# A change to a kernel

A Trainium2 kernel in raw Bass. Each change is traced through the code before it is run; then its result is given, and at the end why.

## The inputs

From the reference program:

~~~python
D_MODEL = 1024
BATCH = 1
SEQ = 256
DEPTH = 2
N_A_LAYERS = DEPTH // 2
N_B_LAYERS = DEPTH - N_A_LAYERS
MLSTM_HEADS = 4
MLSTM_INNER = 2 * D_MODEL
MLSTM_HEAD_DIM = MLSTM_INNER // MLSTM_HEADS
CONV_WIDTH = 4
MLSTM_CHUNK = 128
ATTN_HEADS = 16
ATTN_HEAD_DIM = D_MODEL // ATTN_HEADS
MOBA_BLOCK = 256
MOBA_TOPK = 3
MOBA_QCHUNK = 32
N_EXPERTS = 16
N_GROUPS = 4
EXPERTS_PER_GROUP = N_EXPERTS // N_GROUPS
MOE_TOPK = 2
D_FF_EXPERT = 512
MOE_ROW_BLOCK = 256
DEEPNORM_ALPHA = (2.0 * DEPTH) ** 0.25
DEEPNORM_BETA = (8.0 * DEPTH) ** -0.25
LN_EPS = 1e-5
N_MOD_PER_LAYER = 6
D_FF = 2816
FFN_RESID = 0.5
EPS = 1e-6
GM_WIDTH = 512
GM_GROUPS = 4
GM_GROUP_DIM = GM_WIDTH // GM_GROUPS
GM_CHUNK = 128
MLA_HEADS = 8
MLA_Q_RANK = 384
MLA_KV_RANK = 256
MLA_NOPE = 64
MLA_ROPE = 32
MLA_QK_DIM = MLA_NOPE + MLA_ROPE
MLA_V = 64
MLA_WIDTH = MLA_HEADS * MLA_V
ROPE_THETA = 10000.0
Q_BLOCK = 128
SSD_HEADS = 8
SSD_HEAD_DIM = 64
SSD_INNER = SSD_HEADS * SSD_HEAD_DIM
SSD_GROUPS = 2
def setup_inputs(seed=0):
    out = dict(first_inputs(seed))
    for name, value in second_inputs(seed + 1).items():
        if name != "x":
            out[name + "_2"] = value
    return out
def setup_inputs(seed=0):
    import zlib
    import numpy as np
    out = dict(_drawn_inputs(seed))
    spreads = {}
    factors = {'a_gn_g': 8.0,
     'a_skip': 8.0,
     'gm_v_norm_2': 7.39,
     'mla_q_norm_2': 8.0,
     'mla_kv_norm_2': 5.56,
     'mla_q_gain_2': 8.0,
     'mla_k_gain_2': 8.0,
     'ssd_conv_b_2': 3.019}
    for name, (base, spread) in spreads.items():
        noise = np.random.default_rng([zlib.crc32(name.encode()), seed]).standard_normal(out[name].shape)
        drawn = base * np.exp(spread * noise) if base else spread * noise
        out[name] = __import__('jax').numpy.asarray(drawn.astype(out[name].dtype))
    for name, factor in factors.items():
        out[name] = (out[name] * factor).astype(out[name].dtype)
    return out
~~~

## The kernel

This version passes the check below. Parts that the changes do not touch are left out, as marked.

~~~python
from contextlib import ExitStack
import numpy as np
import concourse.bass as bass
from concourse import mybir
F32 = mybir.dt.float32
F32R = mybir.dt.float32r
I32 = mybir.dt.int32
ALU = mybir.AluOpType
ACT = mybir.ActivationFunctionType
AX = mybir.AxisListType
P = 128
T = 256
TT = T // P
D = 1024
DC = D // P
# ... lines 16 to 27 left out
AH = 16
AD = D // AH
# ... lines 30 to 66 left out
PAIRS = NE // 2
PAIR_UNITS = 6
PAIR_LOOP = (1, PAIRS // 2 - 1)
PAIR_STEPS = ("g", "u", "xg0", "xg1", "hT", "S", "d0", "d1")
LAST_STEPS = ("g", "u", "hT", "S", "d0", "d1")
# ... lines 72 to 77 stand in the diff
    [("conv_b", 16), ("gn_g", 16), ("skip", 16), ("ffn1", 16), ("mix", 16), ("ffn2", 16), ("gmv", 8), ("ssdn", 8),
     ("qn", 6)],
    [("conv_w2", 64), ("conv_b2", 16)],
]
SOURCES = {"b_ada": "b_ada", "c": "c", "kvn": "mla_kv_norm_2", "ln_g": "ln_g", "ln_b": "ln_b", "conv_w": "a_conv_w",
           "conv_b": "a_conv_b", "gn_g": "a_gn_g", "skip": "a_skip", "ffn1": "ffn1_norm_2", "mix": "mix_norm_2",
# ... lines 84 to 87 left out
        self.sem, self.seen = sem, {}
    def upto(self, who, n=1):
        self.seen[who] = self.seen.get(who, 0) + n
        return self.seen[who]
def build(nc, A, out):
    ctx = ExitStack()
    with ctx:
        def sb(name, shape, dt=F32):
            return ctx.enter_context(nc.sbuf_tensor(name, shape, dt))
        def sem(name):
            return ctx.enter_context(nc.semaphore(name))
        wring = sb("wring", [P, WSLOTS, WCOLS])
        X = sb("X", [P, DC, T])
        H = sb("H", [P, DC, T])
        with nc.sbuf_tensor("H2", [P, DC, T], F32) as H2:
            pass
        x_hi = sb("x_hi", [P, DC, T])
        with nc.sbuf_tensor("ada_parts", [P, DC * T], F32) as ada_parts:
            pass
        x_lo = sb("x_lo", [P, DC, T])
        with nc.sbuf_tensor("SQ", [P, DC, T], F32) as SQ:
# ... lines 109 to 142 left out
        with nc.sbuf_tensor("arena", [P, 18904], F32) as arena:
            pass
        with ExitStack() as overlay:
            def part(name, shape):
                return overlay.enter_context(nc.sbuf_tensor(name, shape, F32))
            part("before_y", [P, 5120])
            y_hi, y_lo = (part(name, [P, 4, T]) for name in ("y_hi", "y_lo"))
            part("before_w", [P, 8216 - 7168])
# ... lines 151 to 156 stand in the diff
        w_hi = sb("w_hi", [P, 2, 3, DC * HB])
        w_lo = sb("w_lo", [P, 2, 3, DC * HB])
        h_hi = sb("h_hi", [P, DC, T])
# ... lines 160 to 185 left out
        def mod(layer, s, which, k):
            i = ((layer * 2 + s) * 3 + which) * DC + k
# ... lines 188 to 204 left out
        h_ready = Signal(sem("h_ready"))
        h2_ready = Signal(sem("h2_ready"))
# ... lines 207 to 231 left out
        w_hi_ready, w_lo_ready = ([sem(f"{name}_{part}_ready") for name in ("gate", "up", "down")]
                                  for part in ("hi", "lo"))
        hid_ready = sem("hid_ready")
# ... lines 235 to 241 stand in the diff
        gated_ready = sem("gated_ready")
        over_summed = sem("over_summed")
        flagged = sem("flagged")
# ... lines 245 to 274 left out
        freed = []
# ... lines 276 to 278 left out
        def full(name):
            k = uses[name]
            return bank_full[k % 4], k // 4 + 1
        def drained(name):
            k = uses[name]
            return bank_drained[k % 4], k // 4 + 1
# ... lines 285 to 308 left out
        split = {}
        def raw_tile(phase, q):
            _, tag, k, cols, m = split[phase][1][q]
# ... lines 312 to 321 stand in the diff
                                                 ("xbc", "xbc0", 512, range(4)), ("xbc", "xbc1", 512 + SH, range(4, 8)),
                                                 ("u", "u", GMW, range(4)), ("z", "z", SI, range(4))) for m in ms]
            split[f"mix{l}"] = first, tiles
            first += len(tiles)
            tiles = []
            for n in range(NB):
                tiles += [(f"m{l}.g{n}.{m}", f"m{l}.g{n}.{m // 4}", DC, 512, m % 4) for m in range(DC)]
                tiles += [(f"m{l}.br{n}.{m}", f"m{l}.br{n}", 4, D, m) for m in range(DC)]
            tiles += [(f"m{l}.o{m}", f"m{l}.o{m // 4}", DC, 512, m % 4) for m in range(DC)]
            split[f"merge{l}"] = first, tiles
            first += len(tiles)
# ... lines 333 to 348 left out
        hm = H2[:, 0:DHC, :]
        hsq = H2[:, DHC:2 * DHC, :]
# ... lines 351 to 367 left out
        oa = view(6144, DC, T)
# ... lines 369 to 387 left out
        QT, KT = H, SQ
# ... lines 389 to 398 left out
        def _(pe):
# ... lines 400 to 408 left out
            def weights(tag, wait=True):
                u = len(tags)
                tags.append(tag)
                freed.append(None)
                if wait:
                    pe.wait_ge(w_landed[u % WSLOTS], 48 * (u // WSLOTS + 1))
                return wring[:, u % WSLOTS, :]
            def used_by(name):
                freed[-1] = full(name)
            def product(name, w, rhs, fresh=None, part=P):
                b = fill(name)
                n = w.shape[1]
                for k in range(n):
                    if fresh is not None:
                        pe.wait_ge(fresh.sem, fresh.upto("pe"))
                    last = mm(b[0:part, 0:T], w[:, k, :], rhs[:, k, :], start=(k == 0), stop=(k == n - 1))
                filled(name, last)
            def part_product(phase, q, hi, lo, fresh=False):
                first, tiles = split[phase]
                name, _, n, _, _ = tiles[q]
# ... lines 429 to 435 stand in the diff
                            ready = x_lo_ready if i else x_hi_ready
                            pe.wait_ge(ready.sem, ready.upto("pe"))
                        last = mm(b[:, 0:T], w[:, k, :].bitcast(F32R), x[:, k, :].bitcast(F32R),
# ... lines 439 to 445 stand in the diff
                    if fresh is not None:
                        pe.wait_ge(fresh.sem, fresh.upto("pe"))
                    if moved is not None:
                        pe.wait_ge(*drained(f"{moved}{k}"))
                    last = mm(b[:, 0:T], ones[:, :], src[:, k, :], start=(k == 0), stop=(k == n - 1))
# ... lines 451 to 466 left out
            def ada_unit(n):
                w = weights(f"ada{n}")[:, 0:DC * 512].rearrange("p (k n) -> p k n", k=DC)
# ... lines 469 to 474 left out
                used_by(f"ada{n}")
# ... lines 476 to 492 left out
            h_ready.upto("pe", DC)
            for n in range(2 * DI // 512):
                weights(f"a_w_in{n}", wait=False)
                split_by("w_in", 4 * n + 3)
                for m in range(4 * n, 4 * n + 4):
                    part_product("w_in", m, x_hi, sq_lo, m == 0)
# ... lines 499 to 592 left out
            def layer_norm(tag, y=None):
                column_sums(f"{tag}.mean", X, DC, None if y else sum_ready, y)
                column_sums(f"{tag}.var", SQ, DC, squared)
            def rms_norm(tag):
                column_sums(f"{tag}.ms", SQ, DC, squared)
            def swiglu(tag):
# ... lines 599 to 601 left out
                def up(i, j, fresh=False):
# ... lines 603 to 605 left out
                    for g in range(2):
                        for n, (w, x) in enumerate(((w_hi, h_hi), (w_lo, h_hi), (w_hi, h_lo))):
                            if n < 2:
                                pe.wait_ge((w_hi_ready, w_lo_ready)[n][g], i * BODY + (d0 + j + 1))
                            for c in range(DC):
                                if fresh and g == 0 and n != 1:
                                    part = h_lo_ready if n else h_hi_ready
                                    pe.wait_ge(part.sem, part.upto("pe"))
# ... lines 614 to 646 left out
            def routing(l):
                b = fill(f"logits{l}")
                for i in range(TT):
                    for k in range(DC):
                        if i == 0:
                            pe.wait_ge(h_ready.sem, h_ready.upto("pe"))
# ... lines 653 to 676 left out
            def moe(l):
# ... lines 678 to 688 left out
                def unit(i, odd, n, k, cols):
# ... lines 690 to 704 left out
                def pair(i, odd):
                    first, last_pair = (isinstance(i, int) and 2 * i + odd == p for p in (0, PAIRS - 1))
                    for n in range(2):
                        pe.wait_ge(*(drained(names[n]) if first else pair_drained(l, i, odd - 1, f"xg{n}")))
# ... lines 709 to 726 left out
                    w = [unit(i, odd, 4 + e, FE // P, D) for e in range(2)]
# ... lines 728 to 732 left out
                    for m in range(DC):
                        if last_pair and m and m % 2 == 0:
                            last.then_inc(part_scattered, 1)
                        last = mm(ysum(m), ye[:, m * P:(m + 1) * P], S_e, start=first and m % 2 == 0,
# ... lines 737 to 739 left out
                for p in range(PAIRS):
# ... lines 741 to 743 left out
                    for n in range(PAIR_UNITS):
                        tags.append(f"moe{l}.{p}.{n}")
                        freed.append(pair_full(l, i, odd, ("g", "u", "d1")[n // 2]))
# ... lines 747 to 751 left out
            def general(l, last_uses):
# ... lines 753 to 767 left out
                with pe.Fori(0, NE) as e:
                    pe.wait_ge(over_landed[l], e * 48 + 48)
                    for n in range(blocks):
                        for g in range(2):
                            for k in range(DC):
                                last = mm(bank[1][:, g * T:(g + 1) * T], w[g][:, k, n * HB:(n + 1) * HB], H[:, k, :],
# ... lines 774 to 805 left out
                    if it >= 3:
                        values(it - 3)
            layer_norm("ln00", "y0.")
# ... lines 809 to 818 stand in the diff
                                last = mm(b[:, :], H2[:, k, i * P:(i + 1) * P], w[:, k, :],
                                          start=(k == 0), stop=(k == DC - 1))
# ... lines 821 to 829 stand in the diff
            for n in range(2):
                for i in range(TT):
                    pe.wait_ge(*drained(f"bv{n}.{i}"))
            attention("moba", AH, lambda h: qa[64 * (h % 2):64 * (h % 2) + 64, h // 2, :],
# ... lines 834 to 846 stand in the diff
            layer_norm("ln11")
            for l in range(DEPTH):
                rms_norm(f"f1{l}")
# ... lines 850 to 852 left out
                def unit(tag, k, n):
                    return weights(t + tag)[:, 0:k * n].rearrange("p (k n) -> p k n", k=k)
                def token_major(name, i, w, src, n):
                    b = fill(name)
                    for k in range(w.shape[1]):
                        last = mm(b[:, 0:n], src[:, k, i * P:(i + 1) * P], w[:, k, :],
                                  start=(k == 0), stop=(k == w.shape[1] - 1))
                    filled(name, last)
                weights(f"{t}cq", wait=False)
                for m in range(QR // P):
                    part_product(f"mix{l}", m, x_hi, x_lo, m == 0)
                split_by(f"mix{l}", 2)
                w = unit("ckv", DC, KVR + ROPE)
                for m in range(KVR // P):
                    part_product(f"mix{l}", 3 + m, x_hi, x_lo)
                for i in range(TT):
                    token_major(f"{t}kr{i}", i, w[:, :, KVR:KVR + ROPE], H, ROPE)
                used_by(f"{t}kr1")
                weights(f"{t}xbc0", wait=False)
                for m in range(4):
                    part_product(f"mix{l}", 5 + m, x_hi, x_lo)
                split_by(f"mix{l}", 8)
# ... lines 875 to 880 left out
                w = unit("xbc1", DC, 512 + SH)
                for m in range(4):
                    part_product(f"mix{l}", 9 + m, x_hi, x_lo)
                b = fill(f"{t}dt")
                for i in range(TT):
                    for k in range(DC):
                        last = mm(b[:, i * SH:(i + 1) * SH], H[:, k, i * P:(i + 1) * P], w[:, k, 512:512 + SH],
                                  start=(k == 0), stop=(k == DC - 1))
                filled(f"{t}dt", last)
                used_by(f"{t}dt")
                w = unit("uq", QR // P, MH * QK)
# ... lines 892 to 895 left out
                used_by(f"{t}q1.1")
                w = unit("ukv", KVR // P, MH * (NOPE + MV))
# ... lines 898 to 901 left out
                used_by(f"{t}kv1.1")
# ... lines 903 to 906 left out
                weights(f"{t}u", wait=False)
                for m in range(4):
                    part_product(f"mix{l}", 13 + m, x_hi, x_lo)
                split_by(f"mix{l}", 16)
                w = unit("v", DC, GMW)
                for i in range(TT):
                    token_major(f"{t}v{i}", i, w, H, GMW)
                used_by(f"{t}v1")
                for name, src in (("qT", Qt), ("kT", Kt)):
                    pe.wait_ge(qkrot_ready.sem, qkrot_ready.upto("pe"))
                    for c in range(MH // 2):
                        b = fill(f"{t}{name}{c}")
                        for h in range(2):
                            for i in range(TT):
                                o = h * T + i * P
                                last = nc.tensor.transpose(b[0:QK, o:o + P], src[:, i, 2 * c + h, :], ident[:, :])
                        filled(f"{t}{name}{c}", last)
                weights(f"{t}z", wait=False)
                for m in range(4):
                    part_product(f"mix{l}", 17 + m, x_hi, x_lo)
                split_by(f"mix{l}", 20)
# ... lines 928 to 975 left out
                for n in range(NB):
                    for hf in range(2):
                        weights(f"{t}g{n}.{hf}", wait=False)
# ... lines 979 to 982 left out
                    weights(f"{t}br{n}", wait=False)
# ... lines 984 to 988 left out
                for hf in range(2):
                    weights(f"{t}o{hf}", wait=False)
# ... lines 991 to 1006 left out
        def _(act):
            f = nc.scalar.activation
            def evac(name, dst, src=None, func=ACT.Copy, last=True, **kw):
                act.wait_ge(*full(name))
# ... lines 1011 to 1032 left out
            def high(phase, q):
                first, tiles = split[phase]
                if q >= len(tiles):
                    return
                u = tags.index(tiles[q][1])
                act.wait_ge(w_landed[u % WSLOTS], 48 * (u // WSLOTS + 1))
                bufs = 2 if "mix" in phase else WBUFS
                if q >= bufs:
                    act.wait_ge(*full(tiles[q - bufs][0]))
                f(part_tile(0, phase, q).bitcast(F32R), raw_tile(phase, q), ACT.Copy).then_inc(wt_hi_ready, 1)
            for k in range(DC):
                act.wait_ge(h_ready.sem, h_ready.upto("act"))
                f(x_hi[:, k, :].bitcast(F32R), H[:, k, :], ACT.Copy).then_inc(x_hi_ready.sem, 1)
            for q in range(WBUFS):
                high("w_in", q)
            act.wait_ge(pad_cleared.sem, pad_cleared.upto("act"))
            for n in range(2 * DIC):
                if n < DIC:
                    evac(f"w_in{n}", xm[:, n, PAD:PAD + T])
                else:
                    evac(f"w_in{n}", sz[:, n - DIC, :], func=ACT.Silu)
                high("w_in", n + WBUFS)
# ... lines 1055 to 1096 left out
            def squares(fresh, moved=None):
                for k in range(DC):
                    if moved is None:
                        act.wait_ge(fresh.sem, fresh.upto("act"))
# ... lines 1101 to 1107 stand in the diff
                    for k in range(DC):
# ... lines 1109 to 1114 stand in the diff
            def routing(l):
                act.wait_ge(*drained(f"logits{l}"))
                f(sm[:, 32:64], sm[:, 32:64], ACT.Exp).then_inc(router_exp.sem, 1)
# ... lines 1118 to 1120 left out
            def moe(l):
                for n in range(2):
                    evac(f"xg{l}.{n}", XG[:, 4 * n:4 * n + 4, :].rearrange("p k s -> p (k s)"), bank_of(f"xg{l}.{n}")[:, :])
                def move(i, odd, step, dst, func=ACT.Copy):
# ... lines 1125 to 1136 left out
                with act.If(flag > 0):
                    act.wait_ge(over_filled[l], 1)
                    f(gT, bank[0][0:NE, 0:T], ACT.Copy).then_inc(over_moved[l], 1)
                    for e in range(0, NE, 2):
                        act.wait_ge(over_filled[l], e // 2 + 2)
                        f(gbc[:, e:e + 2, :].rearrange("p a t -> p (a t)"), bank[0][:, :], ACT.Copy) \
# ... lines 1143 to 1147 left out
            def swiglu(tag, n):
                k0, d0, u0 = uses[f"{tag}.0"], n * STEPS, tags.index(f"{tag}.0")
                def high(i, j, part):
                    u = u0 + j
                    act.wait_ge(w_landed[u % WSLOTS], i * 48 + 48 * (u // WSLOTS + 1))
                    f(w_hi[:, j % 2, part, :].bitcast(F32R), wring[:, u % WSLOTS, part * DC * HB:(part + 1) * DC * HB],
                      ACT.Copy).then_inc(w_hi_ready[part], 1)
                def step(i, j, ahead=2):
# ... lines 1156 to 1158 left out
                    if ahead == 2:
                        for part in range(2):
                            high(i, j + 2, part)
                    if ahead >= 1:
                        if not (isinstance(i, int) and i == j == 0):
                            act.wait_ge(down_done.sem, i * BODY + (d0 + j))
                        high(i, j + 1, 2)
                high(0, 0, 0)
                for k in range(DC):
                    act.wait_ge(h_ffn_ready.sem, h_ffn_ready.upto("act"))
                    f(h_hi[:, k, :].bitcast(F32R), H[:, k, :], ACT.Copy).then_inc(h_hi_ready.sem, 1)
                    if k == 3:
                        high(0, 0, 1)
                high(0, 1, 0)
                high(0, 1, 1)
                high(0, 0, 2)
# ... lines 1175 to 1200 left out
            layer_norm("ln00", [(H, h_ready)])
            routing(0)
            moe(0)
            act.wait_ge(rope_in.sem, rope_in.upto("act"))
# ... lines 1205 to 1219 stand in the diff
            layer_norm("ln11", [(X, x_ready)])
            for l in range(DEPTH):
                rms_norm(f"f1{l}")
# ... lines 1223 to 1225 left out
                high(f"mix{l}", 0)
                for k in range(DC):
                    act.wait_ge(h_mix_ready.sem, h_mix_ready.upto("act"))
                    f(x_hi[:, k, :].bitcast(F32R), H[:, k, :], ACT.Copy).then_inc(x_hi_ready.sem, 1)
                high(f"mix{l}", 1)
                for m in range(3):
                    high(f"mix{l}", m + 2)
                    evac(f"{t}cq{m}", cq[:, m, :], last=False)
                    evac(f"{t}cq{m}", SQ[:, m, :], func=ACT.Square)
                for m in range(2):
                    high(f"mix{l}", m + 5)
# ... lines 1237 to 1241 left out
                for m in range(4):
                    high(f"mix{l}", m + 7)
# ... lines 1244 to 1246 left out
                for m in range(4, 8):
                    high(f"mix{l}", m + 7)
# ... lines 1249 to 1254 left out
                for n, src in enumerate((Qt, Kt)):
# ... lines 1256 to 1267 left out
                    f(qksq, src.rearrange("p i h d -> p (i h d)"), ACT.Square).then_inc(qkss_ready.sem, 1)
                    if n:
                        for m in range(2):
                            high(f"mix{l}", m + 15)
# ... lines 1272 to 1275 left out
                for m in range(2, 4):
                    high(f"mix{l}", m + 15)
# ... lines 1278 to 1293 left out
                for m in range(4):
                    high(f"mix{l}", m + 19)
# ... lines 1296 to 1299 left out
                for h in range(SH):
                    act.wait_ge(*full(f"{t}ss{h}"))
# ... lines 1302 to 1313 left out
                for n in range(NB):
                    for m in range(DC):
# ... lines 1316 to 1318 left out
                        if m == 0:
# ... lines 1320 to 1326 left out
                            if n:
                                act.wait_ge(*full(f"{t}br{n - 1}.{DC - 1}"))
                            f(y_hi[:, :, :].bitcast(F32R), (yA, yB, yC)[n], ACT.Copy).then_inc(y_hi_ready.sem, 1)
                    for m in range(DC):
                        high(f"merge{l}", q + WBUFS)
                        q += 1
                        if n == NB - 1:
                            act.wait_ge(merged_ready.sem, merged_ready.upto("act"))
                            f(x_hi[:, m, :].bitcast(F32R), merged[:, m, :], ACT.Copy).then_inc(x_hi_ready.sem, 1)
                for m in range(DC):
                    high(f"merge{l}", q + WBUFS)
# ... lines 1338 to 1344 left out
        def _(dve):
# ... lines 1346 to 1358 left out
            def table(t):
                n = sum(m for _, m in TABLE[t])
                dve.wait_ge(*full(f"table{t}"))
                moved(f"table{t}", v.tensor_copy(pcol[:, t, 0:n], bank_of(f"table{t}")[:, 0:n]))
            table(0)
            def ada(n):
                dve.wait_ge(*full(f"adaT{n}"))
                src = bank_of(f"adaT{n}")[:, :].rearrange("p (m g c) -> p m g c", m=4, g=4)[:, :, :, 0]
                moved(f"adaT{n}", v.tensor_reduce(mods[:, 4 * n:4 * n + 4], src, AX.X, ALU.add))
            def finish_ada(n0, n1):
# ... lines 1369 to 1373 left out
                for g in range(0, 4 * ADA_UNITS, 3 * DC):
                    first, end = max(g + DC, c0), min(g + 3 * DC, c1)
                    if first < end:
                        last = ts(mods[:, first:end], mods[:, first:end], 1.0, None, ALU.add)
                link(last)
            def modulate(dst, layer, s, ready):
                for k in range(DC):
                    ts(dst[:, k, :], X[:, k, :], mod(layer, s, 1, k), mod(layer, s, 0, k), ALU.mult, ALU.add) \
                        .then_inc(ready.sem, 1)
            for n in range(ADA_FIRST):
                if n == 1:
                    for kk in range(DC // 2):
                        dve.wait_ge(*full(f"x{kk}"))
# ... lines 1387 to 1393 left out
            def scale_residual():
                dve.wait_ge(h_ready.sem, h_ready.upto("dve", DC))
                link(ts(X[:, :, :], X[:, :, :], ALPHA, None, ALU.mult))
            def low(phase, q):
                first, tiles = split[phase]
                if q < len(tiles):
# ... lines 1400 to 1408 stand in the diff
            for q in range(WBUFS):
                low("w_in", q)
            scale_residual()
# ... lines 1412 to 1417 left out
            def conv(src, dst, m, taps):
                link(ts(dst[:, m, :], src[:, m, 0:T], taps[0], None, ALU.mult))
                for j in range(1, CONV):
                    ins = stt(dst[:, m, :], src[:, m, j:j + T], taps[j], dst[:, m, :], ALU.mult, ALU.add)
# ... lines 1422 to 1424 left out
            for n in range(2 * DIC // 4):
                for m in range(4 * n, 4 * n + 4):
                    if m < DIC:
                        dve.wait_ge(*drained(f"w_in{m}"))
                        conv(xm, xc, m, [vec("conv_w", j * DIC + m) for j in range(CONV)])
                    low("w_in", m + WBUFS)
# ... lines 1431 to 1435 left out
            def log1p_exp(e, u, d, z):
                dve.wait_ge(aexp_ready.sem, aexp_ready.upto("dve"))
                link(ts(u, e, 1.0, None, ALU.add))
                link(ts(d, u, 1.0, None, ALU.subtract))
# ... lines 1440 to 1453 left out
            link(stt(lrow[1], lrow[1], 0.0, lrow[2], ALU.min, ALU.subtract))
            link(v.tensor_tensor_scan(lrow[4], lrow[6], lrow[1], 0.0, ALU.mult, ALU.add))
            tt(lrow[3], lrow[0], lrow[4], ALU.subtract).then_inc(stab_ready.sem, 1)
# ... lines 1457 to 1460 left out
            def mlstm_num(h):
                dve.wait_ge(*full(f"den{h}"))
# ... lines 1463 to 1468 left out
                for a in range(2):
                    name = f"num{h}.{a}"
                    dve.wait_ge(*full(name))
                    moved(name, tt(hm[:, 2 * a:2 * a + 2, :], bank_of(name)[:, :].rearrange("p (a t) -> p a t", a=2),
                                   rows(den_s, 2), ALU.mult))
                dve.wait_ge(*full(f"gmean{h}"))
# ... lines 1475 to 1489 left out
            for h in range(NH):
# ... lines 1491 to 1496 left out
                for i in range(TT):
                    dve.wait_ge(*full(f"v{h}.{i}"))
# ... lines 1499 to 1501 left out
                dve.wait_ge(*full(f"mbc{h}"))
# ... lines 1503 to 1506 left out
                dve.wait_ge(*full(f"mS{h}"))
                dve.wait_ge(wexp_ready.sem, wexp_ready.upto("dve"))
                b = bank_of(f"mS{h}")
                stt(Pm[h % 2][:, 0, :], b[:, 0:T], DH ** -0.5, W[:, 0, :], ALU.mult, ALU.mult)
# ... lines 1511 to 1517 stand in the diff
                b = pcol[:, t, r + (layer * 2 + s) * DC:r + (layer * 2 + s + 1) * DC]
                for n, (_, shift, scale, _) in enumerate(outs):
# ... lines 1520 to 1523 left out
                for n, (_, shift, scale, _) in enumerate(outs):
                    link(tt(lnv[:, 2 * n + 1, :], lnv[:, 2 * n + 1, :], mods[:, shift:shift + DC], ALU.add))
                for m in range(DC):
                    if y:
# ... lines 1528 to 1533 stand in the diff
                        else:
                            dve.wait_ge(scattered, PAIRS * (layer + 1))
                        stt(X[:, m, :], ysum(m), mod(layer, s, 2, m), X[:, m, :], ALU.mult, ALU.add) \
                            .then_inc(sum_ready.sem, 1)
                dve.wait_ge(*full(f"{tag}.mean"))
# ... lines 1539 to 1544 left out
                if not outs:
# ... lines 1546 to 1548 left out
                    return
                for n, (dst, _, _, ready) in enumerate(outs):
                    for m in range(DC):
# ... lines 1552 to 1557 stand in the diff
                link(last)
                for m in range(DC):
                    last = ts(X[:, m, :], X[:, m, :], lnv[:, 5, m:m + 1], None, ALU.add)
                link(last)
            def modulation(layer, s):
                return (layer * 2 + s) * 3 * DC, ((layer * 2 + s) * 3 + 1) * DC
            def rms_norm(tag, gain, l, ready):
                dve.wait_ge(*drained(f"{tag}.ms"))
                link(v.reciprocal(nrm[:, 0, :], nrm[:, 0, :]))
                for k in range(DC):
                    stt(H[:, k, :], X[:, k, :], vec(gain, l * DC + k), nrm[:, 0, :], ALU.mult, ALU.mult) \
                        .then_inc(ready.sem, 1)
                dve.wait_ge(ready.sem, ready.upto("dve", DC))
            def routing(l):
# ... lines 1572 to 1575 left out
                dve.wait_ge(*full(f"logits{l}"))
                b = bank_of(f"logits{l}")[:, 0:TT * NE].rearrange("p (n m) -> p n m", n=TT)
                link(v.tensor_reduce(top, b, AX.X, ALU.max))
                moved(f"logits{l}", tt(e, b, each(top, NE), ALU.subtract))
# ... lines 1580 to 1610 left out
                dve.wait_ge(*full(f"rank{l}"))
# ... lines 1612 to 1623 left out
            def moe(l):
# ... lines 1625 to 1630 left out
                dve.wait_ge(*full(f"over{l}"))
# ... lines 1632 to 1634 left out
                def pair(i, odd):
                    last_pair = isinstance(i, int) and 2 * i + odd == PAIRS - 1
                    if not last_pair:
                        first = isinstance(i, int) and 2 * i + odd == 0
                        dve.wait_ge(*(full(f"xg{l}.1") if first else pair_full(l, i, odd - 1, "xg1")))
# ... lines 1640 to 1665 left out
            def swiglu(tag, n):
                k0, d0, u0 = uses[f"{tag}.0"], n * STEPS, tags.index(f"{tag}.0")
                def low(i, j, part):
                    dve.wait_ge(w_hi_ready[part], i * BODY + (d0 + j + 1))
                    tt(w_lo[:, j % 2, part, :].bitcast(F32R),
                       wring[:, (u0 + j) % WSLOTS, part * DC * HB:(part + 1) * DC * HB], w_hi[:, j % 2, part, :],
                       ALU.subtract).then_inc(w_lo_ready[part], 1)
                def step(i, j, ahead=2):
# ... lines 1674 to 1681 left out
                    tt(hid_lo[:, j % 2, :].bitcast(F32R), hid[:, :], hid_hi[:, j % 2, :], ALU.subtract) \
                        .then_inc(hid_ready, 1)
                    if ahead == 2:
                        for part in range(2):
                            low(i, j + 2, part)
                    if ahead >= 1:
                        low(i, j + 1, 2)
                low(0, 0, 0)
                for k in range(DC):
                    dve.wait_ge(h_hi_ready.sem, h_hi_ready.upto("dve"))
                    tt(h_lo[:, k, :].bitcast(F32R), H[:, k, :], h_hi[:, k, :], ALU.subtract).then_inc(h_lo_ready.sem, 1)
                low(0, 0, 1)
                low(0, 1, 0)
                low(0, 1, 1)
                low(0, 0, 2)
# ... lines 1697 to 1704 left out
            def attention(tag, heads, score):
# ... lines 1706 to 1708 left out
                def scores(h):
                    name, c, S = f"{tag}.s{h}", 64 + 8 * (h % 2), Ss[h % 2]
                    dve.wait_ge(*full(name))
# ... lines 1712 to 1728 left out
            def rotary_angles():
# ... lines 1730 to 1741 left out
                link(ts(cs, cs, magic, None, ALU.subtract))
# ... lines 1743 to 1749 left out
                ts(cs, cs, lim, -lim, ALU.min, ALU.max).then_inc(rope_in.sem, 1)
            layer_norm("ln00", 0, 0, "y0.", [(H, *modulation(0, 1), h_ready)])
            routing(0)
# ... lines 1753 to 1762 stand in the diff
            done = [0]
            def half_step(tag):
                swiglu(tag, done[0] // STEPS)
# ... lines 1766 to 1770 left out
                        dve.wait_ge(down_done.sem, done[0])
                    stt(X[:, m, :], ysum(m), 0.5, X[:, m, :], ALU.mult, ALU.add).then_inc(x_ready.sem, 1)
            for l in range(DEPTH):
# ... lines 1774 to 1783 stand in the diff
                for name, src, n, gain, r in (("cq", cq, 3, "qn", 0), ("ckv", ckv, 2, "kvn", 1)):
                    dve.wait_ge(*drained(f"{t}{name}ms"))
                    link(v.reciprocal(nrm[:, r, :], nrm[:, r, :]))
                    for m in range(n):
                        last = stt(src[:, m, :], src[:, m, :], vec(gain, l * n + m), nrm[:, r, :], ALU.mult, ALU.mult)
# ... lines 1789 to 1793 left out
                dve.wait_ge(*full(f"{t}dt"))
# ... lines 1795 to 1804 left out
                for n, src in enumerate((Qt, Kt)):
                    ss = sm[:, 96 + 16 * n:112 + 16 * n]
                    if n:
                        dve.wait_ge(*full(f"{t}wT"))
# ... lines 1809 to 1814 left out
                    flat = src.rearrange("p i h d -> p (i h) d")
                    link(tt(flat, flat, each(ss, QK), ALU.mult))
                    link(tt(flat, flat, rows(gainb[:, n, l, :], TT * MH), ALU.mult))
                    for i in range(TT):
                        x1, x2 = src[:, i, :, NOPE:NOPE + HR], src[:, i, :, NOPE + HR:QK]
# ... lines 1820 to 1823 left out
                    x1, x2 = src[:, :, :, NOPE:NOPE + HR], src[:, :, :, NOPE + HR:QK]
                    tt(x1, rt[0], rt[1], ALU.subtract)
# ... lines 1826 to 1837 left out
                for g in range(GMG):
                    dve.wait_ge(*full(f"{t}sp{g}"))
# ... lines 1840 to 1846 left out
                for i in range(TT):
                    dve.wait_ge(*full(f"{t}xs{i}"))
# ... lines 1849 to 1851 left out
                for g in range(SG):
                    dve.wait_ge(*full(f"{t}cb{g}"))
# ... lines 1854 to 1858 left out
                def decay_terms(h):
                    ts(Mh[h % 2][:, 0, 0:P], upper[:, 0, 0:P], 1.0, da[:, 0, h:h + 1], ALU.subtract, ALU.mult)
                    ts(Mh[h % 2][:, 1, :], upper[:, 1, :], 1.0, da[:, 1, h:h + 1], ALU.subtract, ALU.mult) \
                        .then_inc(decay_in.sem, 1)
                def output(c):
                    name = f"{t}y{2 * c}"
                    dve.wait_ge(*full(name))
# ... lines 1866 to 1889 left out
                for n in range(NB):
# ... lines 1891 to 1897 left out
                    for m in range(DC):
                        name, gate = f"{t}br{n}.{m}", sig[n % 2][:, m, :]
                        dve.wait_ge(*full(name))
# ... lines 1901 to 1914 left out
                for m in range(DC):
                    dve.wait_ge(*full(f"{t}o{m}"))
# ... lines 1917 to 1922 left out
        def _(sp):
            nxt = [0]
            def slot_free(u):
                if u >= WSLOTS:
                    sp.wait_ge(*freed[u - WSLOTS])
            def load(tag, *pieces):
# ... lines 1929 to 1933 left out
                for n, (src, k) in enumerate(pieces):
                    cols = src.shape[1]
                    inc = 48 - 16 * (len(pieces) - 1) if n == 0 else 16
                    sp.dma_start(wring[:, u % WSLOTS, o:o + k * cols].rearrange("p (k n) -> p k n", k=k),
                                 src.rearrange("(k p) n -> p k n", p=P)).then_inc(w_landed[u % WSLOTS], inc)
# ... lines 1939 to 1964 left out
            def moe(l):
# ... lines 1966 to 1968 left out
                def pair(i, odd):
                    for n in range(PAIR_UNITS):
# ... lines 1971 to 1976 left out
                        src, e = mats[n // 2], 2 * odd + n % 2
# ... lines 1978 to 1986 left out
                with sp.If(flag > 0):
                    sp.wait_ge(*freed[nxt[0] - 1])
# ... lines 1989 to 2038 left out
            for name, src, o in (("k", A["b_w_kv"], 0), ("v", A["b_w_kv"], D), ("q", A["b_wq"][0], 0)):
                for n in range(2):
                    load(f"b{name}{n}", (src[:, o + n * 512:o + (n + 1) * 512], DC))
            for n in range(2):
                load(f"bo{n}", (A["b_wo"][0][:, n * 512:(n + 1) * 512], DC))
# ... lines 2044 to 2069 left out
        def _(pool):
# ... lines 2071 to 2098 left out
            g.affine_select(out=neg_qk[:, :, :], in_=neg_qk[:, :, :], compare_op=ALU.is_ge, fill=NEG, **r_less_c)
            g.affine_select(out=alibi[:, :, :], in_=alibi[:, :, :], compare_op=ALU.is_ge, fill=NEG, **r_less_c)
            g.iota(slot_no[:, :], pattern=[[1, SLOTS]], base=1, channel_multiplier=0,
# ... lines 2102 to 2111 stand in the diff
        'mix_norm_2', 'w_in_2', 'gm_v_norm_2', 'gm_w_s_2', 'gm_b_s_2', 'mla_q_norm_2', 'mla_kv_norm_2', 'mla_w_uq_2',
        'mla_w_ukv_2', 'mla_q_gain_2', 'mla_k_gain_2', 'ssd_conv_w_2', 'ssd_conv_b_2', 'ssd_dt_bias_2', 'ssd_a_log_2',
        'ssd_d_2', 'ssd_norm_2', 'w_branch_2', 'w_out_2', 'ffn2_norm_2', 'ffn2_w_in_2', 'ffn2_w_out_2']
# ... lines 2115 to 2129 left out
~~~

## The check

Each version is built for the chip and then run in the instruction-level simulator with its race detector on. The run must end, and the outputs must be finite and agree with the reference within bounds. A version can fail by a data race, a semaphore race, a deadlock, NaN or inf, wrong values, a read of memory that it has not written, or a refusal by the build. The simulator fills memory that was never written with NaN and refuses most reads of bytes that still belong to an earlier tile.

## Change 1, to the kernel above

~~~diff
--- before.py
+++ after.py
@@ -72,6 +72,7 @@
 BODY = 4
 STEPS = FF // HB
 WBUFS = 3
+POOL_FROM = 9
 TABLE = [
     [("c", 8), ("b_ada", 112), ("kvn", 4)],
     [("ln_g", 32), ("ln_b", 32), ("conv_w", 64)],
@@ -151,6 +152,10 @@
             wt_merge = [part(name, [P, WBUFS, DC * P]) for name in ("wm_hi", "wm_lo")]
         with ExitStack() as overlay:
             wt_mix = [part(name, [P, 2, DC * P]) for name in ("wx_hi", "wx_lo")]
+        with ExitStack() as overlay:
+            part("before_moba", [P, 8192])
+            b_hi, b_lo = (part(name, [P, DC, T]) for name in ("b_hi", "b_lo"))
+            wt_moba = [part(name, [P, WBUFS, DC * P]) for name in ("wb_hi", "wb_lo")]
         with ExitStack() as overlay:
             part("before_w_in", [P, 12336])
             wt_w_in = [part(name, [P, WBUFS, DC * P]) for name in ("wi_hi", "wi_lo")]
@@ -235,7 +240,7 @@
         sum_done = sem("sum_done")
         part_scattered = sem("part_scattered")
         normed = Signal(sem("normed"))
-        wt_hi_ready, wt_lo_ready = sem("wt_hi_ready"), sem("wt_lo_ready")
+        wt_hi_ready, wt_lo_ready, pool_lo_ready = (sem(name) for name in ("wt_hi_ready", "wt_lo_ready", "pool_lo_ready"))
         x_hi_ready, x_lo_ready = Signal(sem("x_hi_ready")), Signal(sem("x_lo_ready"))
         y_hi_ready, y_lo_ready = Signal(sem("y_hi_ready")), Signal(sem("y_lo_ready"))
         slots_ready = sem("slots_ready")
@@ -312,10 +317,20 @@
             return wring[:, tags.index(tag) % WSLOTS, 0:k * cols].rearrange("p (k n) -> p k n", k=k)[:, :, m * P:(m + 1) * P]
         def part_tile(lo, phase, q):
             k = split[phase][1][q][2]
-            w = (wt_w_in if phase == "w_in" else wt_mix if "mix" in phase else wt_merge)[lo]
+            w = (wt_w_in if phase == "w_in" else wt_moba if phase == "moba" else wt_mix if "mix" in phase else wt_merge)[lo]
             return w[:, q % w.shape[1], 0:k * P].rearrange("p (k n) -> p k n", k=k)
+        def low_ready(phase, q):
+            first, tiles = split[phase]
+            per_layer = len(split["mix0"][1]) - POOL_FROM
+            layer = int(phase[-1]) if phase[-1].isdigit() else 0
+            if "mix" in phase and q >= POOL_FROM:
+                return pool_lo_ready, layer * per_layer + q - POOL_FROM + 1
+            return wt_lo_ready, first + q + 1 - per_layer * (layer + ("merge" in phase))
         split["w_in"] = 0, [(f"w_in{m}", f"a_w_in{m // 4}", DC, 512, m % 4) for m in range(2 * DIC)]
         first = 2 * DIC
+        split["moba"] = first, [(f"{name}{m}", f"{unit}{m // 4}", DC, 512, m % 4)
+                                for name, unit in (("bk", "bk"), ("bq", "bq"), ("y1.", "bo")) for m in range(DC)]
+        first += 3 * DC
         for l in range(DEPTH):
             tiles = [(f"m{l}.{tag}{m}", f"m{l}.{unit}", DC, cols, m % 4)
                      for tag, unit, cols, ms in (("cq", "cq", QR, range(3)), ("ckv", "ckv", KVR + ROPE, range(2)),
@@ -429,7 +444,7 @@
                 b = fill(name)
                 for i, (w, x) in enumerate(((0, hi), (1, hi), (0, lo))):
                     if i < 2:
-                        pe.wait_ge((wt_hi_ready, wt_lo_ready)[i], first + q + 1)
+                        pe.wait_ge(*(low_ready(phase, q) if i else (wt_hi_ready, first + q + 1)))
                     w = part_tile(w, phase, q)
                     for k in range(n):
                         if fresh and i != 1:
@@ -439,7 +454,7 @@
                                   start=(i + k == 0), stop=(i == 2 and k == n - 1))
                 filled(name, last)
             def split_by(phase, q):
-                freed[-1] = wt_lo_ready, split[phase][0] + q + 1
+                freed[-1] = low_ready(phase, q)
             def column_sums(name, src, n, fresh=None, moved=None):
                 b = fill(name)
                 for k in range(n):
@@ -809,10 +824,11 @@
             routing(0)
             moe(0)
             layer_norm("ln01")
-            for name, src, fresh in (("k", H2, h2_ready), ("v", H2, None), ("q", H, h_ready)):
+            h2_ready.upto("pe", DC)
+            for name in "kvq":
                 for n in range(2):
-                    w = weights(f"b{name}{n}")[:, 0:DC * 512].rearrange("p (k n) -> p k n", k=DC)
                     if name == "v":
+                        w = weights(f"b{name}{n}")[:, 0:DC * 512].rearrange("p (k n) -> p k n", k=DC)
                         for i in range(TT):
                             b = fill(f"bv{n}.{i}")
                             for k in range(DC):
@@ -821,9 +837,12 @@
                             filled(f"bv{n}.{i}", last)
                         used_by(f"bv{n}.{TT - 1}")
                         continue
+                    weights(f"b{name}{n}", wait=False)
+                    q = 4 * n + (DC if name == "q" else 0)
+                    split_by("moba", q + 3)
                     for m in range(4):
-                        product(f"b{name}{4 * n + m}", w[:, :, m * P:(m + 1) * P], src, fresh if n + m == 0 else None)
-                    used_by(f"b{name}{4 * n + 3}")
+                        part_product("moba", q + m, b_hi, b_lo, n + m == 0)
+            h_ready.upto("pe", DC)
             for m in range(DC):
                 pe.wait_ge(*drained(f"bk{m}"))
                 pe.wait_ge(*drained(f"bq{m}"))
@@ -834,13 +853,11 @@
                       lambda h: ka[64 * (h % 2):64 * (h % 2) + 64, h // 2, :],
                       lambda h, i: va[:, i, h * AD:(h + 1) * AD])
             for n in range(2):
-                w = weights(f"bo{n}")[:, 0:DC * 512].rearrange("p (k n) -> p k n", k=DC)
-                if n == 0:
-                    for h in range(0, AH, 2):
-                        pe.wait_ge(*drained(f"moba.o{h}"))
+                weights(f"bo{n}", wait=False)
+                q = 2 * DC + 4 * n
+                split_by("moba", q + 3)
                 for m in range(4):
-                    product(f"y1.{4 * n + m}", w[:, :, m * P:(m + 1) * P], oa)
-                used_by(f"y1.{4 * n + 3}")
+                    part_product("moba", q + m, b_hi, b_lo, n + m == 0)
             layer_norm("ln10", "y1.")
             routing(1)
             moe(1)
@@ -1101,7 +1118,10 @@
                     else:
                         act.wait_ge(*drained(f"{moved}{k}"))
                     f(SQ[:, k, :], X[:, k, :], ACT.Square).then_inc(squared.sem, 1)
-            def layer_norm(tag, outs):
+            def input_parts(src):
+                for k in range(DC):
+                    f(b_hi[:, k, :].bitcast(F32R), src[:, k, :], ACT.Copy).then_inc(x_hi_ready.sem, 1)
+            def layer_norm(tag, outs, after_first=None):
                 squares(centered)
                 evac(f"{tag}.var", nrm[:, 0, :], func=ACT.Sqrt, scale=1.0 / D, bias=eps_ln[:, :])
                 for n, (dst, ready) in enumerate(outs):
@@ -1109,6 +1129,8 @@
                         act.wait_ge(normed.sem, normed.upto("act"))
                         offset = lnv[:, 2 * n + 1, k:k + 1] if dst is not X else vec("ln_b", (2 * DEPTH - 1) * DC + k)
                         f(dst[:, k, :], dst[:, k, :], ACT.Identity, bias=offset).then_inc(ready.sem, 1)
+                    if n == 0 and after_first:
+                        after_first()
             def rms_norm(tag, moved=None):
                 squares(x_ready, moved)
                 evac(f"{tag}.ms", nrm[:, 0, :], func=ACT.Sqrt, scale=1.0 / D, bias=eps_rms[:, :])
@@ -1205,15 +1227,33 @@
             for a in range(2):
                 last = f(trig[:, a, :, :], trig[:, a, :, :], ACT.Sin)
             last.then_inc(rope_ready.sem, 1)
-            layer_norm("ln01", [(H2, h2_ready), (H, h_ready)])
+            def kv_input():
+                act.wait_ge(h2_ready.sem, h2_ready.upto("act", DC))
+                high("moba", 0)
+                input_parts(H2)
+                for q in range(1, WBUFS):
+                    high("moba", q)
+            h_ready.upto("act", DC)
+            layer_norm("ln01", [(H2, h2_ready), (H, h_ready)], kv_input)
             for m in range(DC):
+                high("moba", m + WBUFS)
                 evac(f"bk{m}", ka[:, m, :])
+            act.wait_ge(h_ready.sem, h_ready.upto("act", DC))
+            input_parts(H)
             for n in range(2):
                 for i in range(TT):
                     evac(f"bv{n}.{i}", va[:, i, n * 512:(n + 1) * 512], bank_of(f"bv{n}.{i}")[:, :])
             for m in range(DC):
+                if m + WBUFS < DC:
+                    high("moba", DC + m + WBUFS)
                 evac(f"bq{m}", qa[:, m, :], scale=AD ** -0.5)
             attention("moba", AH, oa)
+            high("moba", 2 * DC)
+            for h in range(0, AH, 2):
+                act.wait_ge(*drained(f"moba.o{h}"))
+            input_parts(oa)
+            for m in range(1, DC):
+                high("moba", 2 * DC + m)
             layer_norm("ln10", [(H, h_ready)])
             routing(1)
             moe(1)
@@ -1400,9 +1440,9 @@
                     dve.wait_ge(wt_hi_ready, first + q + 1)
                     tt(part_tile(1, phase, q).bitcast(F32R), raw_tile(phase, q), part_tile(0, phase, q),
                        ALU.subtract).then_inc(wt_lo_ready, 1)
-            def x_low(src, k, lo=x_lo):
+            def x_low(src, k, lo=x_lo, hi=x_hi):
                 dve.wait_ge(x_hi_ready.sem, x_hi_ready.upto("dve"))
-                tt(lo[:, k, :].bitcast(F32R), src[:, k, :], x_hi[:, k, :], ALU.subtract).then_inc(x_lo_ready.sem, 1)
+                tt(lo[:, k, :].bitcast(F32R), src[:, k, :], hi[:, k, :], ALU.subtract).then_inc(x_lo_ready.sem, 1)
             modulate(H, 0, 0, h_ready)
             for k in range(DC):
                 x_low(H, k, sq_lo)
@@ -1511,7 +1551,7 @@
                 moved(f"mS{h}", stt(Pm[h % 2][:, 1, P:T], b[:, T + P:2 * T], DH ** -0.5, W[:, 1, P:T], ALU.mult, ALU.mult))
             mlstm_num(NH - 1)
             mlstm_out(NH - 1)
-            def layer_norm(tag, layer, s, y=None, outs=()):
+            def layer_norm(tag, layer, s, y=None, outs=(), after_first=None, beside=None):
                 t, r = col["ln_g"]
                 g = pcol[:, t, r + (layer * 2 + s) * DC:r + (layer * 2 + s + 1) * DC]
                 t, r = col["ln_b"]
@@ -1528,6 +1568,8 @@
                         dve.wait_ge(*full(f"{y}{m}"))
                         moved(f"{y}{m}", stt(X[:, m, :], bank_of(f"{y}{m}")[:, 0:T], mod(layer, s, 2, m), X[:, m, :],
                                              ALU.mult, ALU.add))
+                        if beside:
+                            beside(m)
                     else:
                         if m < DC - 2:
                             dve.wait_ge(part_scattered, layer * (DC // 2 - 1) + m // 2 + 1)
@@ -1552,6 +1594,8 @@
                         stt(dst[:, m, :], X[:, m, :], lnv[:, 2 * n, m:m + 1], nrm[:, 0, :], ALU.mult, ALU.mult) \
                             .then_inc(normed.sem, 1)
                     ready.upto("dve", DC)
+                    if n == 0 and after_first:
+                        after_first()
                 dve.wait_ge(normed.sem, normed.upto("dve", DC * len(outs)))
                 for m in range(DC):
                     last = stt(X[:, m, :], X[:, m, :], lnv[:, 4, m:m + 1], nrm[:, 0, :], ALU.mult, ALU.mult)
@@ -1753,10 +1797,30 @@
             rotary_angles()
             moe(0)
             kv_shift = DEPTH * 6 * DC
-            layer_norm("ln01", 0, 1, None, [(H2, kv_shift, kv_shift + DC, h2_ready), (H, *modulation(1, 0), h_ready)])
+            def input_lows(src):
+                for k in range(DC):
+                    x_low(src, k, b_lo, b_hi)
+            def kv_input():
+                low("moba", 0)
+                input_lows(H2)
+                for q in range(1, WBUFS):
+                    low("moba", q)
+            layer_norm("ln01", 0, 1, None, [(H2, kv_shift, kv_shift + DC, h2_ready), (H, *modulation(1, 0), h_ready)],
+                       kv_input)
+            for q in range(WBUFS, DC + WBUFS):
+                low("moba", q)
+            input_lows(H)
+            for q in range(DC + WBUFS, 2 * DC):
+                low("moba", q)
+            dve.wait_ge(*full(f"bq{DC - 1}"))
             attention("moba", AH, lambda h, dst, b, i, n: stt(dst, alibi[:, i, 0:n], 2.0 ** (-8.0 * (h + 1) / AH), b,
                                                               ALU.mult, ALU.add))
-            layer_norm("ln10", 1, 0, "y1.", [(H, *modulation(1, 1), h_ready)])
+            low("moba", 2 * DC)
+            input_lows(oa)
+            for m in range(1, WBUFS):
+                low("moba", 2 * DC + m)
+            layer_norm("ln10", 1, 0, "y1.", [(H, *modulation(1, 1), h_ready)],
+                       beside=lambda m: low("moba", 2 * DC + m + WBUFS))
             routing(1)
             moe(1)
             layer_norm("ln11", 1, 1)
@@ -1774,10 +1838,13 @@
                 rms_norm(f"f1{l}", "ffn1", l, h_ffn_ready)
                 half_step(f"f1{l}")
                 rms_norm(f"mx{l}", "mix", l, h_mix_ready)
+                low(f"mix{l}", 0)
                 for k in range(DC):
                     x_low(H, k)
                 t = f"m{l}."
                 v.memset(xb[:, :, 0:PAD], 0.0).then_inc(pad_cleared.sem, 1)
+                for q in range(1, POOL_FROM):
+                    low(f"mix{l}", q)
                 dve.wait_ge(pad_cleared.sem, pad_cleared.upto("dve"))
                 x8, a8, u8 = sm[:, 128:144], sm[:, 144:160], sm[:, 160:176]
                 dtv, da = sm[:, 416:432].rearrange("p (i h) -> p i h", i=TT), sm[:, 432:448].rearrange("p (i h) -> p i h", i=TT)
@@ -2102,10 +2169,10 @@
                    allow_small_or_imprecise_dtypes=True).then_inc(consts_made, 1)
             for l in range(DEPTH):
                 first, tiles = split[f"mix{l}"]
-                for q in range(len(tiles)):
+                for q in range(POOL_FROM, len(tiles)):
                     pool.wait_ge(wt_hi_ready, first + q + 1)
                     g.tensor_tensor(part_tile(1, f"mix{l}", q).bitcast(F32R), raw_tile(f"mix{l}", q),
-                                    part_tile(0, f"mix{l}", q), ALU.subtract).then_inc(wt_lo_ready, 1)
+                                    part_tile(0, f"mix{l}", q), ALU.subtract).then_inc(pool_lo_ready, 1)
 _INS = ['x', 'c', 'w_ada', 'b_ada', 'ln_g', 'ln_b', 'a_w_in', 'a_conv_w', 'a_conv_b', 'a_wq', 'a_wk', 'a_wv', 'a_w_if',
         'a_b_if', 'a_gn_g', 'a_skip', 'a_w_out', 'b_w_kv', 'b_wq', 'b_wo', 'moe_w_router', 'moe_b_router',
         'moe_w_gate', 'moe_w_up', 'moe_w_down', 'positions_2', 'ffn1_norm_2', 'ffn1_w_in_2', 'ffn1_w_out_2',
~~~

### Trace

1. Hunks in order.
 - `POOL_FROM = 9` is added.
 - The arena overlay gains `b_hi`, `b_lo` and `wt_moba`.
 - A semaphore `pool_lo_ready` is added.
 - `part_tile` gains a "moba" case, `low_ready` computes the low-part threshold, and `split["moba"]` holds 24 tiles and shifts `first` for later phases.
 - PE `part_product` and `split_by` use `low_ready`.
 - PE K, Q and output projections become `part_product`; V stays plain.
 - ACT gains `input_parts`, `after_first`, `kv_input` and `high("moba", ...)`.
 - DVE gains the `hi` argument, `after_first`, `beside`, and lows for moba and for mix tiles 0 to 8.
 - Pool starts mix at tile 9 and increments `pool_lo_ready`.

2. Space. In fp32 columns: `before_moba` 0–8192, `b_hi` to 10240, `b_lo` to 12288, `wb_hi` (3 × 1024) to 15360, `wb_lo` to 18432. The arena is 18904 columns, so 1888 bytes remain. `oa = view(6144, DC, T)` ends at 8192, which meets `b_hi` without overlap. The other arena views are left out. `H2` is released before `x_hi` is allocated, so they share bytes; the moba input therefore uses `b_hi`, and copying `H2` into it does not overwrite its source.

3. Do the `wt_lo_ready` thresholds match its increments? `w_in` gives 32, moba 24, so mix0 has first = 56. The mix list has 3+2+4+4+4+4 = 21 tiles, so `per_layer` = 12. mix0 tile 0 waits for 57 and tile 8 for 65; DVE has made 32+24+9 = 65 by then. merge0 has first = 77 and subtracts 12, so its tile 0 waits for 66. Its tile count is 3·16+8 = 56. mix1 has first = 133, minus 12 gives 122 for tile 0, and 65+56 = 121 precede it. merge1 has first = 154, minus 24: 131 for tile 0, against 121+9 = 130 before it. Pool's first tile waits for 1 in layer 0 and 13 in layer 1. "w_in" and "moba" do not end in a digit, so layer is 0. Each of the two semaphores now has one printed incrementing engine.

4. Do the Signal counts stay level? `x_hi_ready`: three `input_parts` calls add 24, DVE takes 24 in three `input_lows`, and PE takes 8 at bk0, bq0 and y1.0, since `n + m == 0` there. `x_lo_ready` goes the same way. `h_ready` on ACT: 8 were taken for `w_in`, `h_ready.upto("act", DC)` skips ln00's 8, and the later wait asks 24, after modulate, ln00 and ln01. PE: 8, then routing 16, then the untimed `upto` 24, so routing(1) asks 25 to 32. `h2_ready` is asked for 8 and gets 8.

5. First trips inside ln01. DVE writes `H2`, incrementing `normed`; ACT adds the offset and then waits for `h2_ready` 8 before `high("moba", 0)` and `input_parts(H2)`. DVE meanwhile is in `low("moba", 0)`, waiting for `wt_hi_ready` 33. ACT needs only the landed bk0 unit and the first normalised half, both already possible, so neither waits for the other's later work. DVE reads `H2` in `x_low` after `x_hi_ready`, which follows ACT's writes. PE's plain V reads of `H2` come after bk0's waits, which carry the same order even though `fresh` is gone.

6. Tile reuse, middle trip. `high("moba", 3)` waits on `full("bk0")`, because `bufs` is 3. `low` for tile 3 waits for 36 on `wt_hi_ready`; ACT produced that after PE finished bk0, so PE is off both old halves. DVE's own read of the old high half precedes bk0, which waited for that low.

7. Could the ACT loop block itself? At m=5, `high("moba", 8)` needs bq0 landed and bk5 full. bk5 needs low 5, issued after high 5 at m=2, and its bank needs bk1 drained, done at m=1. bq0's ring slot depends on `WSLOTS`, which is left out. With four slots it waits for bk0's low 3; with three for bk1's low 7, available after m=4. With two it would wait for bv0, and bv0.1 would need the bank that bk5 holds undrained, a cycle. Nothing printed gives two slots, so that cycle stays an unseen condition.

8. `b_hi` is overwritten by `input_parts(H)`. The preceding `evac(f"bk{m}", ...)` up to m=7 waits for PE to finish bk7, hence every read of the H2 parts. DVE writes `b_lo` only after the new `x_hi_ready`, so it inherits that order. High 11 to 15 wait on bq0 to bq4; DVE follows with lows 11 to 15 in the same order. Nothing here needs a later DVE action.

9. Attention may reuse the overlay. `dve.wait_ge(*full(f"bq{DC - 1}"))` holds DVE until PE has read the last parts, and ACT's bq7 evacuation does the same for ACT. Afterwards ACT waits `drained(f"moba.o{h}")` before reading `oa`. PE's removed wait on those drains is replaced by its `x_hi_ready` wait, which stands behind them. `high("moba", 16)` is issued before those drains, and the printed tail does not show the attention body.

10. Last trips. High 17 and 18 wait for bq6 and bq7, high 19 for y1.0. DVE has done lows 16 to 18, consumes y1.0 and calls `beside(0)`, low 19, which high 19 permits. y1.3 needs that low. `beside(4)` is low 23 for y1.7; `beside(5)` to (7) ask 24 to 26 and are dropped by `q < len(tiles)`. y1.4 reuses y1.0's bank after DVE drained it. No cycle.

11. Ring slots. `split_by` frees bk, bq and bo units at lows 3, 7, 11, 15, 19, 23. Each low follows its high, so SP overwrites only after both readers. bv keeps the PE fill as its release.

12. Mix phase. DVE issues low 0, the x lows, the pad memset, then lows 1 to 8 before its older work. High 8 comes in ACT's first xbc loop; printed lines before it need PE tiles and the already queued pad signal. The DVE ms waits come after those lows, and on PE tile 8 precedes the left-out lines. Pool's tile 9 takes slot 1 after high 9, which waits on full tile 7, so the DVE-written low of tile 7 is finished with. The hidden ACT lines 1237–1241 cannot be judged.

13. Legality and values. New ACT and DVE outputs are SBUF tiles written as F32R, and DVE takes two inputs from partition 0 of SBUF. Three products cover hi·hi, lo·hi and hi·lo, as in `w_in`. The DVE page of the Trainium skill warns that program order alone does not make a same-engine read after write safe; `H2` is re-read by ACT behind `act.wait_ge(h2_ready.sem, ...)`, `H` behind the `h_ready` wait, and `oa` behind the drains.

14. No fault follows from the printed lines. The riskiest new access is the rewrite of `b_hi` and `b_lo` for the query input, closed by the evacuation of bk7; next is the overlay's reuse by attention, closed by the DVE wait on bq7. The forecast is a pass, with the unseen arena views and `WSLOTS` as the remaining doubt.

Verdict before the run: it passes the check (chance of passing: 80 in 100).

### Result

The version passed the check.

## Why change 1 passed

A near version failed with a data race:

~~~text
RaceCondition: Single-core race (core 0)
WRITE(arena) without proper synchronization with prior op READ(wb_lo) which is PE instruction #2607, but this WRITE is only synchronized with PE instructions through #2594.
Prior Instruction I-3367 :  PE Matmult out=[dt.float32@bank3_set:[[512, 128], [1, 256]]] in=[dt.float32r@b_hi_set+1024:[[2048, 128], [1, 256]], dt.float32r@wb_lo_set+1536:[[3072, 128], [1, 128]]] start_tensor_calc=False stop_tensor_calc=False tile_size=(128, 128) tile_position=(0, 0) 
Current Instruction I-16601 : DVE Memset out=[dt.float32@arena_set+16984:[[18904, 128], [1, 128]]] mode=Const constant=4048155338 
~~~

From that version to this one:

~~~diff
--- before.py
+++ after.py
@@ -1813,4 +1813,5 @@
             for q in range(DC + WBUFS, 2 * DC):
                 low("moba", q)
+            dve.wait_ge(*full(f"bq{DC - 1}"))
             attention("moba", AH, lambda h, dst, b, i, n: stt(dst, alibi[:, i, 0:n], 2.0 ** (-8.0 * (h + 1) / AH), b,
                                                               ALU.mult, ALU.add))
~~~

The weakest place is the hand-over from the query projection to MoBA attention. The new operands are overlays of `arena`: `wb_lo` starts at column 8192 + 2 × 2048 + 3072 = 15360 and ends at 18432, and attention writes into that range.

The near version lacks only `dve.wait_ge(*full(f"bq{DC - 1}"))`. DVE then left `low("moba", 15)` knowing little of PE: that low waits for `wt_hi_ready` 48, and ACT's `high("moba", 15)` waits only for `full("bq4")`.

The message fits this. The read `wb_lo_set+1536` is slot 1, k = 4, `arena` columns 16896 to 17023. The DVE memset covers 16984 to 17111, so 40 columns overlap. PE is ordered only through #2594; if that is bq4's last matmul, bq5 (tile 13, slot 13 % 3 = 1) has eight high-by-high matmuls, and its fifth low-weight matmul is #2607. That this read is bq5's is likely: the message prints no tile name.

The restored wait holds DVE until bq7 has filled, and PE completes matmuls in program order, so every matmul on the query parts has finished first. ACT is held the same way by `evac(f"bq{m}", ...)`. The rule, that a write needs an ordering after an earlier read, is in the message.

The trace in hindsight. The forecast was right. No step that carries the forecast is false. One detail of step 12 is not supported: it counts a pad signal among the printed lines before high 8, but no printed ACT line of the mix phase waits on `pad_cleared`; such a wait could only stand in the left-out lines.

Step 9 decided it: it named the overlay's reuse by attention and quoted the DVE wait on bq7, exactly the line whose absence raced. Step 14 put the `b_hi` rewrite ahead of that reuse, though the near version's run shows the reuse is where a line was needed.

Step 7's open doubt, a cycle if `WSLOTS` were two, is settled for this build by the pass. Steps 2, 9 and 12 rested on left-out arena views, the attention body and ACT's ckv lines; the pass shows no conflict there in the simulator, and no chip run is shown.

To carry over. When new operands are overlaid on an arena that a later phase writes, check for each writing engine that its last wait before that phase covers the final reader, not merely the reader that freed a part-tile buffer a few tiles earlier.
